# A change to a kernel

A Trainium2 kernel in raw Bass. Each change is traced through the code before it is run; then its result is given, and at the end why.

## The inputs

From the reference program:

~~~python
D_MODEL = 1024
BATCH = 1
SEQ = 256
DEPTH = 2
GRID_W = 64
CTX_LEN = 256
QBLK = 128
ROPE_THETA = 10000.0
EPS = 1e-6
POOL_GROUPS = 4
POOL_CH = 64
POOL_DIM = POOL_GROUPS * POOL_CH
POOL_WINDOWS = (2, 4, 8, 16)
HEAD_DIM = 64
GQA_HEADS = 12
GQA_KV_HEADS = 4
GQA_GROUP = GQA_HEADS // GQA_KV_HEADS
GQA_Q_DIM = GQA_HEADS * HEAD_DIM
GQA_KV_DIM = GQA_KV_HEADS * HEAD_DIM
L0_IN = POOL_DIM + GQA_Q_DIM + 2 * GQA_KV_DIM
L0_MIX = POOL_DIM + GQA_Q_DIM
MLA_HEADS = 8
MLA_NOPE = 64
MLA_ROPE = 32
MLA_QK = MLA_NOPE + MLA_ROPE
MLA_V = 64
MLA_Q_LORA = 384
MLA_KV_LORA = 256
NA_HEADS = 8
NA_HEAD_DIM = 64
NA_DIM = NA_HEADS * NA_HEAD_DIM
NA_ROWS = 8
NA_COLS = 16
L1_IN = MLA_Q_LORA + MLA_KV_LORA + MLA_ROPE + 3 * NA_DIM
L1_MIX = MLA_HEADS * MLA_V + NA_DIM
FFN_DIM = -(-8 * D_MODEL // (3 * 256)) * 256
D_MIX = D_MODEL
GLA_HEADS = 4
GLA_DK = 64
GLA_DV = 128
GLA_QK = GLA_HEADS * GLA_DK
GLA_WIDTH = GLA_HEADS * GLA_DV
GLA_LOWRANK = 16
GLA_TAU = 16.0
GLA_CHUNK = 64
def setup_inputs(seed=0):
    out = dict(first_inputs(seed))
    for name, value in second_inputs(seed + 1).items():
        if name != "x":
            out[name + "_2"] = value
    return out
def setup_inputs(seed=0):
    import zlib
    import numpy as np
    out = dict(_drawn_inputs(seed))
    spreads = {}
    factors = {'l0_norm_mix': 2.675,
     'l0_pool_scale': 2.695,
     'l0_q_gain': 8.0,
     'l0_k_gain': 8.0,
     'l1_norm_mix': 7.551,
     'l1_mla_q_a_gain': 8.0,
     'l1_mla_kv_a_gain': 6.71,
     'l1_mla_q_gain': 8.0,
     'l1_mla_k_gain': 8.0,
     'l1_na_q_gain': 8.0,
     'l1_na_k_gain': 8.0,
     'l1_na_rpb': 8.0,
     'norm1_w_2': 4.784,
     'gla_a_b_2': 4.927,
     'gla_norm_w_2': 8.0,
     'conv_b_2': 30.759,
     'ssd_norm_w_2': 31.259,
     'norm2_w_2': 3.755,
     'final_norm_w_2': 8.113,
     'd_skip_2': 8.0}
    for name, (base, spread) in spreads.items():
        noise = np.random.default_rng([zlib.crc32(name.encode()), seed]).standard_normal(out[name].shape)
        drawn = base * np.exp(spread * noise) if base else spread * noise
        out[name] = jnp.asarray(drawn.astype(out[name].dtype))
    for name, factor in factors.items():
        out[name] = (out[name] * factor).astype(out[name].dtype)
    return out
~~~

## The kernel

This version passes the check below. Parts that the changes do not touch are left out, as marked.

~~~python
import itertools
from contextlib import ExitStack
import numpy as np
import concourse.bass as bass
from concourse import mybir
F32 = mybir.dt.float32
BF16 = mybir.dt.bfloat16
F32R = mybir.dt.float32r
I32 = mybir.dt.int32
ALU = mybir.AluOpType
ACT = mybir.ActivationFunctionType
AX = mybir.AxisListType
D, T, PB = 1024, 256, 128
KD = D // PB
EPS = 1e-6
WC = 384
SLOT, SLOTS = KD * WC, 4
PART = 2 * D
HD = 64
GRID_W, NA_COLS, NA_ROWS = 64, 16, 8
NEG = -1.0e30
CQ, NQ, CKV, KR, NK, NV, L1N = 0, 384, 896, 1152, 1184, 1696, 2208
GQ, GK, GV, GG, GA, SZ, SDT, L2N, CONV = 0, 256, 512, 1024, 1536, 1552, 2064, 2072, 768
F0, F2, NE = 2816, 3584, 8
ROWS = {
    0: dict(qk=(0, 1024)),
    1: dict(qk=(0, 1024), mq=(1024, 768), mk=(1792, 768)),
    2: dict(ab=(0, 256), gn=(256, 128), sn=(384, 512), dtb=(896, 8), alog=(904, 8), dskip=(912, 8),
            fin=(1024, 1024)),
}
ROWW = 2560
COLS, _at = {}, 0
for _n, _w in (("cond", KD * 3), ("ada_b", 4 * 48), ("n_mix", 4 * KD), ("n_ffn", 4 * KD), ("qa", 3),
               ("kva", 2), ("conv_w", 2 * 24), ("conv_b", 2 * 6), ("router", KD * NE), ("pool", 2)):
    COLS[_n] = (_at, _w)
    _at += _w
COLW = _at
PAIRED = (0, 3, 1, 4, 2, 5, 6, 9, 7, 10, 8, 11)
FFNS = ("l0_ffn", "l1_ffn", "ffn2", "moe")
GUESS = 1597463007.0
SQ = ("ident", "tri", "trig", "blkg", "negm", "ones", "iota", "fold")
def chunks(n):
    return [(a, min(WC, n - a)) for a in range(0, n, WC)]
class Signal:
    def __init__(self, nc, ctx, name):
        self.sem = ctx.enter_context(nc.semaphore(name))
        self.base = 0
    def at(self, n):
        return self.base + n
    def done(self, n):
        self.base += n
class Place:
    n = 0
class Signals:
    def __init__(self, sig):
        self.ready = sig("ready")
        self.turned = sig("turned")
        self.evacuated = sig("evacuated")
        self.made = sig("made")
        self.scored = sig("scored")
        self.maxed = sig("maxed")
        self.expd = sig("expd")
        self.p_turned = sig("p_turned")
        self.p_copied = sig("p_copied")
        self.summed = sig("summed")
        self.scaled = sig("scaled")
        self.kq_turned = sig("kq_turned")
        self.kq_kept = sig("kq_kept")
        self.weighted = sig("probs_weighted")
        self.out_kept = sig("out_kept")
        self.up_done = sig("up_done")
        self.silu_done = sig("silu_done")
        self.act_done = sig("act_done")
        self.hop_a = sig("hop_a")
        self.hop_b = sig("hop_b")
        self.hop_c = sig("hop_c")
        self.hop_d = sig("hop_d")
        self.down_done = sig("down_done")
        self.hi_gu = sig("hi_gate_up")
        self.hi_d = sig("hi_down")
        self.prod = sig("product_made")
        self.act_hi = sig("hidden_hi")
        self.ada_rows = sig("ada_rows")
        self.ada_kept = sig("ada_kept")
        self.ada_cols = sig("ada_cols")
        self.ada_out = sig("ada_out")
# ... lines 87 to 92 stand in the diff
class MixSignals:
    def __init__(self, sig):
        self.al_turned, self.al_kept = sig("alpha_turned"), sig("alpha_kept")
        self.la_product, self.la_made, self.softplus = sig("decay_product"), sig("decay_sum"), sig("decay_softplus")
        self.la_final, self.cums, self.decays = sig("decay_log"), sig("decay_cums"), sig("chunk_decays")
        self.decays_kept, self.bb_kept, self.ex_made = sig("chunk_decays_kept"), sig("cum_kept"), sig("rest_made")
        self.exps = sig("gla_exps")
        self.x8_made, self.dt_log, self.da_made = sig("dt_sum"), sig("dt_log"), sig("dt_made")
        self.conv_made, self.xb_made, self.xb_turned = sig("conv_made"), sig("conv_silu"), sig("conv_turned")
        self.xh_kept, self.cum_made, self.cum_kept = sig("x_tokens"), sig("ssd_cums"), sig("ssd_cums_kept")
        self.el_made, self.xdt_made, self.xdt2_made = sig("ssd_exps"), sig("x_dt"), sig("x_dt_rest")
        self.seg_made, self.seg_kept, self.seg_exp = sig("seg_rows"), sig("seg_kept"), sig("seg_exps")
        self.qk_scaled, self.kt_scaled = sig("gla_qk_scaled"), sig("gla_k_rest")
        self.qk_turned, self.qk_kept = sig("gla_qk_turned"), sig("gla_qk_kept")
        self.scored, self.att_made = sig("gla_scored"), sig("gla_masked")
        self.st_made, self.st_kept = sig("gla_chunk_states"), sig("gla_states")
        self.out_made, self.out_squared = sig("gla_out"), sig("gla_out_squared")
        self.cb_made, self.w_made, self.ss_made, self.ss_kept = sig("ssd_cb"), sig("ssd_w"), sig("ssd_state"), sig("ssd_state_kept")
        self.y_made, self.off_made, self.y_gated, self.y_squared = sig("ssd_y"), sig("ssd_y_rest"), sig("ssd_y_gated"), sig("ssd_y_squared")
        self.silus = sig("gate_silus")
    def done(self):
        for s, n in ((self.al_turned, 1), (self.al_kept, 1), (self.la_product, 1), (self.la_made, 1), (self.softplus, 1),
                     (self.la_final, 1), (self.cums, 1), (self.decays, 1), (self.decays_kept, 1), (self.bb_kept, 1),
                     (self.ex_made, 1), (self.exps, 1), (self.x8_made, 1), (self.dt_log, 1), (self.da_made, 1),
                     (self.conv_made, 6), (self.xb_made, 6), (self.xb_turned, 3), (self.xh_kept, 3), (self.cum_made, 1),
                     (self.cum_kept, 1), (self.el_made, 1), (self.xdt_made, 1), (self.xdt2_made, 1), (self.seg_made, 4),
                     (self.seg_kept, 4), (self.seg_exp, 4), (self.qk_scaled, 1), (self.kt_scaled, 1), (self.qk_turned, 4),
                     (self.qk_kept, 4), (self.scored, 2), (self.att_made, 2), (self.st_made, 8), (self.st_kept, 4),
                     (self.out_made, 2), (self.out_squared, 2), (self.cb_made, 1), (self.w_made, 2), (self.ss_made, 1),
                     (self.ss_kept, 1), (self.y_made, 1), (self.off_made, 1), (self.y_gated, 1), (self.y_squared, 1),
                     (self.silus, 1)):
            s.done(n)
class Chain:
    def __init__(self, nc, ctx, name):
        self.sem = ctx.enter_context(nc.semaphore(name))
        self.n = 0
    def __call__(self, eng, ins):
        self.n += 1
        ins.then_inc(self.sem, 1)
        eng.wait_ge(self.sem, self.n)
def program(nc, d, out):
    ctx = ExitStack()
    with ctx:
        build(nc, ctx, d, out)
def build(nc, ctx, d, out):
    offsets = {}
    def sb(name, shape, dt=F32):
        offsets[name] = nc.sbuf_base
        return ctx.enter_context(nc.sbuf_tensor(name, shape, dt))
    def halves_of(name, cols):
        return nc.alloc_sbuf_tensor_at(name + "_halves", [PB, cols], F32R, offset=offsets[name])
    X, XC = sb("x_sb", [PB, 2, D]), sb("ctx_sb", [PB, 2, D])
    XN = sb("normed_or_mix", [PB, 4, D])
    HT = sb("turned", [PB, KD, 512])
    P = sb("projected", [PB, 4 * L1N])
    RING = sb("weights", [PB, SLOTS, SLOT])
    AUX = sb("aux", [PB, 4096])
    EX = sb("extra", [PB, 5120])
    Pb, PT = sb("probs", [PB, 2, 512]), sb("probs_turned", [PB, 2, 512])
    QT, KT = sb("q_turned", [PB, 2, 256]), sb("k_turned", [PB, 2, 512])
    GB = sb("gate_rows", [PB, D])
    ADA = sb("modulations", [PB, 4, 48, 3])
    MA = sb("mod_scale", [PB, 2, KD])
    ROW = sb("row_params", [PB, ROWW])
    COL = sb("column_params", [PB, COLW])
    CS = sb("silu_cond", [PB, KD, 32])
    SQT = sb("square_consts", [PB, len(SQ), PB])
    MKG = sb("gla_mask", [PB, PB], I32)
    ROPE = sb("rope_tables", [PB, 2, 2, 48])
    COUNT = sb("most_tokens", [1, 2], I32)
    SM = sb("small", [PB, 256])
    Z16 = sb("zeros_bf16", [PB, 512], BF16)
    XNR, HTR, PR, EXR = (halves_of(n, c) for n, c in (("normed_or_mix", 4 * D), ("turned", 4 * D), ("projected", 4 * L1N),
                                                      ("extra", 5120)))
    RINGR = halves_of("weights", SLOTS * SLOT)
    PS = ctx.enter_context(nc.psum_tensor("ps", [PB, 8, 512], F32))
    ident, tri, trig, blkg, negm, ones, iota, fold = (SQT[:, i, :] for i in range(len(SQ)))
    def col(name, i=0, n=1):
        a = COLS[name][0] + i
        return COL[:, a:a + n]
# ... lines 173 to 175 left out
    def sig(name):
        return Signal(nc, ctx, name)
    dve_step, act_step = Chain(nc, ctx, "dve_step"), Chain(nc, ctx, "act_step")
# ... lines 179 to 185 left out
    S = Signals(sig)
# ... lines 187 to 206 left out
    for layer in range(2):
        planned(f"w_in{layer}", len(chunks(L2N)) + 2)
        planned("ada", 10, 44 + 10 * layer)
        planned(f"w_out{layer}", len(chunks(D)))
        planned("ffn2" if layer == 0 else "moe", F2 // PB * (1 if layer == 0 else NE))
# ... lines 212 to 297 left out
    ada = ADA[:, :, :, :].rearrange("p l t c -> p (l t) c")
# ... lines 299 to 301 left out
            arrived(pe, a + i)
            if i >= 2:
                pe.wait_ge(S.ada_kept.sem, S.ada_kept.at(i - 1))
            for turn_ in range(KD // strips):
                for j in range(strips):
                    k = turn_ * strips + j
                    mm = pe.matmul(PS[32 * j:32 * (j + 1), 5 + i % 2, 0:WC], CS[:, k, :],
                                   RING[:, (a + i) % SLOTS, k * WC:(k + 1) * WC],
                                   start=(turn_ == 0), stop=(turn_ == KD // strips - 1))
            mm.then_inc(S.ada_rows.sem, 1)
        rows(0)
        for i in range(n):
            if i + 1 < n:
                rows(i + 1)
            if i == 0 and between is not None:
                between()
            if i == n - 1 and ahead is not None:
                ahead()
            pe.wait_ge(S.ada_kept.sem, S.ada_kept.at(i + 1))
            if i >= 1:
                pe.wait_ge(S.ada_out.sem, S.ada_out.at(i))
            for m in range(per):
                t = pe.matmul(PS[:, 7, 4 * m:4 * m + 3], adar[:, i % 2, m * PB:(m + 1) * PB], fold[:, 0:3],
                              start=True, stop=True)
            t.then_inc(S.ada_cols.sem, 1)
    def keep_rows(act, i):
        act.wait_ge(S.ada_rows.sem, S.ada_rows.at(i + 1))
        if i >= 2:
            act.wait_ge(S.ada_cols.sem, S.ada_cols.at(i - 1))
        release(act)
        act.activation(adar[:, i % 2, :], PS[:, 5 + i % 2, 0:WC], ACT.Copy).then_inc(S.ada_kept.sem, 1)
    def keep_cols(act, i):
        c = plan[place.n + i][1]
        act.wait_ge(S.ada_cols.sem, S.ada_cols.at(i + 1))
        act.activation(ada[:, c * per:(c + 1) * per, :],
                       PS[:, 7, 0:4 * per].rearrange("p (m c) -> p m c", c=4)[:, :, 0:3],
                       ACT.Copy).then_inc(S.ada_out.sem, 1)
    def ada_copies(act, i):
        keep_rows(act, i)
        keep_cols(act, i)
    def ada_bias(dve, n):
        c = plan[place.n][1]
        o = ada[:, c * per:(c + n) * per, :]
        dve.wait_ge(S.ada_out.sem, S.ada_out.at(n))
        return dve.tensor_tensor(o, o, col("ada_b", c * per, n * per).unsqueeze(2).broadcast_to([PB, n * per, 3]), ALU.add)
    def ada_done(n):
        place.n += n
        for s in (S.ada_rows, S.ada_kept, S.ada_cols, S.ada_out):
            s.done(n)
    def feed_batch(block, n):
        @block.sync
        def _(sp):
            feed(sp, place.n + SLOTS, place.n + n + SLOTS)
    def rsqrt(dve, r, v, u):
        dve_step(dve, dve.tensor_scalar(r.bitcast(I32), v.bitcast(I32), -0.5, GUESS, ALU.mult, ALU.add))
        dve_step(dve, dve.tensor_scalar(v, v, -0.5, None, ALU.mult))
        for i in range(3):
            dve_step(dve, dve.tensor_tensor(u, r, r, ALU.mult))
            dve_step(dve, dve.tensor_tensor(u, u, v, ALU.mult))
            last = dve.scalar_tensor_tensor(out=r, in0=u, scalar=1.5, in1=r, op0=ALU.add, op1=ALU.mult)
            if i < 2:
                dve_step(dve, last)
        return last
    def gate_products(pe, gates):
        for g, (dst, layer, part, c) in enumerate(gates):
            for k in range(KD):
                mm = pe.matmul(PS[:, 2 * g + k // 4, k % 4 * PB:(k % 4 + 1) * PB],
                               ADA[:, layer, part * KD + k, c:c + 1].broadcast_to([PB, PB]), ident,
                               start=True, stop=True)
            mm.then_inc(S.gate_made.sem, 1)
    def keep_gate(act, g, gates):
        act.wait_ge(S.gate_made.sem, S.gate_made.at(g + 1))
        act.activation(gates[g][0], PS[:, 2 * g:2 * g + 2, :].rearrange("p a n -> p (a n)"),
                       ACT.Copy).then_inc(S.gate_kept.sem, 1)
    def modulate(streams, norm, rows=None, batch=0, gates=(), own=False, begin=(), loads=()):
        bank = lambda k: (k + 2 * len(gates)) % 5
        nb = 2 * len(streams)
        xs = [st[0][:, b, :] for st in streams for b in range(2)]
        r, ss, u = (SM[:, a:a + nb] for a in (16, 8, 20))
        with nc.Block() as block:
# ... lines 382 to 387 stand in the diff
                    act.dma_start(to, at).then_inc(const_in.sem, 16)
                if rows is not None:
                    act.dma_start(ROW[:, :], d["rows"][rows].partition_broadcast(PB)).then_inc(rows_in.sem, 16)
                early = batch - 3 if begin else 0
                for i in range(early):
                    ada_copies(act, i)
                if begin:
                    act.wait_ge(x_in.sem, 32)
                for b in range(0, nb, 2):
                    sq = act.activation(XN[:, b, :], xs[b], ACT.Square, accum_out=SM[:, 8 + b:9 + b])
                sq.then_inc(S.hop_a.sem, 1)
                for i in range(early, min(early + 2, batch)):
                    keep_rows(act, i)
                    if begin:
                        keep_cols(act, i)
                act.wait_ge(S.hop_b.sem, S.hop_b.at(1))
                for b in range(0, nb, 2):
                    act.activation(XN[:, b, :], xs[b], ACT.Copy, scale=SM[:, 16 + b:17 + b]).then_inc(S.ready.sem, 1)
                for g in range(len(gates)):
                    keep_gate(act, g, gates)
                if begin:
                    for i in range(early + 2, batch):
# ... lines 410 to 418 stand in the diff
            def _(pe):
                turns = iter(range(KD))
                def turn_some(n):
                    for k in itertools.islice(turns, n):
                        if k == 0:
                            pe.wait_ge(S.ready.sem, S.ready.at(nb // 2))
                            pe.wait_ge(S.hop_c.sem, S.hop_c.at(nb))
# ... lines 426 to 432 stand in the diff
                if batch:
                    ada_products(pe, batch, between=lambda: gate_products(pe, gates), ahead=lambda: turn_some(5))
                else:
                    gate_products(pe, gates)
                turn_some(KD)
            @block.vector
            def _(dve):
                if begin:
                    dve.wait_ge(x_in.sem, 32)
                for b in range(1, nb, 2):
                    dve_step(dve, dve.tensor_tensor(XN[:, b, :], xs[b], xs[b], ALU.mult))
                    dve_step(dve, dve.reduce_sum(SM[:, 8 + b:9 + b], XN[:, b, :], AX.X))
                dve.wait_ge(S.hop_a.sem, S.hop_a.at(1))
                dve_step(dve, dve.tensor_scalar(ss, ss, 1.0 / D, EPS, ALU.mult, ALU.add))
                rsqrt(dve, r, ss, u).then_inc(S.hop_b.sem, 1)
                dve.wait_ge(S.hop_b.sem, S.hop_b.at(1))
                for b in range(1, nb, 2):
                    dve.tensor_scalar(XN[:, b, :], xs[b], SM[:, 16 + b:17 + b], None, ALU.mult).then_inc(S.hop_c.sem, 2)
# ... lines 451 to 460 stand in the diff
                        kept = dve.tensor_scalar(HT[:, k, o], PS[:, bank(k), o], MA[:, s, k:k + 1],
                                                 ADA[:, layer, part * KD + k, c:c + 1], ALU.mult, ALU.add)
                    kept.then_inc(S.ht_kept.sem, 1)
                if batch and not own:
                    ada_bias(dve, batch)
# ... lines 466 to 472 stand in the diff
        S.hop_a.done(1)
        S.hop_b.done(1)
        if rows is not None:
            rows_in.done(16)
    def turn(src, tiles, nb, dst, scale=None):
        with nc.Block() as block:
            @block.tensor
            def _(pe):
                for k in range(tiles):
                    for b in range(nb):
                        t = pe.transpose(PS[:, k, b * PB:(b + 1) * PB], src(b)[:, k * PB:(k + 1) * PB], ident)
                    t.then_inc(S.turned.sem, 1)
            @block.vector
            def _(dve):
                for k in range(tiles):
                    dve.wait_ge(S.turned.sem, S.turned.at(k + 1))
                    if scale is None:
                        dve.tensor_copy(dst(k), PS[:, k, 0:nb * PB])
                    else:
                        dve.tensor_scalar(dst(k), PS[:, k, 0:nb * PB], scale(k), None, ALU.mult)
        S.turned.done(tiles)
    def linear(src, kt, n, blocks, store):
        a = place.n
        ch = chunks(n)
        jobs = [(i, c0, w, b) for i, (c0, w) in enumerate(ch) for b in blocks(c0)]
        total = len(jobs)
        with nc.Block() as block:
            @block.sync
            def _(sp):
                feed(sp, a + SLOTS, a + len(ch) + SLOTS)
            @block.tensor
            def _(pe):
                for q, (i, c0, w, b) in enumerate(jobs):
                    slot = (a + i) % SLOTS
                    if q == 0 or jobs[q - 1][0] != i:
                        arrived(pe, a + i)
                    if q >= 8:
                        pe.wait_ge(S.evacuated.sem, S.evacuated.at(q - 7))
                    for k in range(kt):
                        mm = pe.matmul(PS[:, q % 8, 0:w], src(k)[:, b * PB:(b + 1) * PB],
                                       RING[:, slot, k * w:(k + 1) * w], start=(k == 0), stop=(k == kt - 1))
                    mm.then_inc(S.made.sem, 1)
            @block.vector
            def _(dve):
                for q, (i, c0, w, b) in enumerate(jobs):
                    dve.wait_ge(S.made.sem, S.made.at(q + 1))
                    if q == len(jobs) - 1 or jobs[q + 1][0] != i:
                        release(dve)
                    store(dve, PS[:, q % 8, 0:w], b, c0, w).then_inc(S.evacuated.sem, 1)
        S.made.done(total)
        S.evacuated.done(total)
        place.n += len(ch)
    def split_linear(toks, h_hi, h_lo, pieces, n, blocks, store, src=None, cols_major=0, beside=None, gates=(), nb=0):
        a, first, per_chunk = place.n, 2 * len(gates), KD // 2
        ch = chunks(n)
        bank = lambda q: (q + first) % 8
        if src is None:
            src = lambda k: PS[:, bank(k), 0:toks]
        units = [[(b, c0, w) for b in blocks(c0)] for c0, w in ch]
        units += [[(None, i * (WC // PB) + m, T) for m in range(WC // PB)] for i in range(cols_major // WC)]
        starts = [sum(len(u) for u in units[:i]) for i in range(len(units) + 1)]
        wide = lambda i: ch[i][1] if i < len(ch) else WC
        total = len(units)
        slot = lambda i: (a + i) % SLOTS
        hi_piece = lambda i, p: pieces[(i * per_chunk + p) % len(pieces)][:, 0:2 * wide(i)]
        raw = lambda ring, i, p: ring[:, slot(i) * SLOT + 2 * p * wide(i):slot(i) * SLOT + 2 * (p + 1) * wide(i)]
        flat = RING[:, :, :].rearrange("p s n -> p (s n)")
        with nc.Block() as block:
            if beside is not None:
                @block.gpsimd
                def _(pool):
                    beside(pool)
            @block.sync
            def _(sp):
                feed(sp, a + SLOTS, a + total + SLOTS)
            @block.tensor
            def _(pe):
                gate_products(pe, gates)
                for k in range(KD if nb else 0):
                    if bank(k) < first:
                        pe.wait_ge(S.gate_kept.sem, S.gate_kept.at(bank(k) // 2 + 1))
                    for b in range(nb):
                        t = pe.transpose(PS[:, bank(k), b * PB:(b + 1) * PB], XN[:, b, k * PB:(k + 1) * PB], ident)
                    t.then_inc(S.turned.sem, 1)
                for i in range(total):
                    for q in range(starts[i], starts[i + 1]):
                        if q < 8 and bank(q) < first:
                            pe.wait_ge(S.gate_kept.sem, S.gate_kept.at(bank(q) // 2 + 1))
# ... lines 561 to 563 left out
                    for k in range(KD):
# ... lines 565 to 570 left out
                        for j, (b, c0, wd) in enumerate(units[i]):
                            o = PS[:, bank(starts[i] + j), 0:wd]
                            if b is None:
                                m = slice(j * PB, (j + 1) * PB)
# ... lines 575 to 577 left out
                            else:
                                t = slice(b * PB, (b + 1) * PB)
# ... lines 580 to 585 left out
            def _(act):
                for g in range(len(gates)):
                    keep_gate(act, g, gates)
                for i in range(total):
                    arrived(act, a + i)
                    for p in range(per_chunk):
# ... lines 592 to 595 left out
                        for k in range(2 * p, 2 * p + 2) if i == 0 else ():
                            if nb:
                                act.wait_ge(S.turned.sem, S.turned.at(k + 1))
                            act.activation(h_hi(k), src(k), ACT.Copy).then_inc(S.h_hi.sem, 1)
            @block.vector
            def _(dve):
# ... lines 602 to 612 left out
                for i in range(total):
# ... lines 614 to 617 left out
                    for j, (b, c0, wd) in enumerate(units[i]):
                        store(dve, PS[:, bank(starts[i] + j), 0:wd], b, c0, wd).then_inc(S.evacuated.sem, 1)
        if nb:
            S.turned.done(KD)
# ... lines 622 to 629 left out
    def add_gated(x):
        def store(dve, ps, b, c0, w):
            t = AUX[:, 3072 + b % 2 * 512:3072 + b % 2 * 512 + w]
            dve_step(dve, dve.tensor_tensor(t, ps, GB[:, c0:c0 + w], ALU.mult))
            return dve.tensor_tensor(x[:, b % 2, c0:c0 + w], x[:, b % 2, c0:c0 + w], t, ALU.add)
# ... lines 635 to 677 left out
    def down_products(pe, j, n, outs, start=False, stop=False):
# ... lines 679 to 682 left out
        for b, banks in outs:
            o = slice(b * PB, (b + 1) * PB)
            for h, bank in enumerate(banks):
                c = slice(h * 512, (h + 1) * 512)
                pe.matmul(PS[:, bank, :], hi[:, o], w_hi[:, c], start=start, stop=False)
                pe.matmul(PS[:, bank, :], hi[:, o], w_lo[:, c], start=False, stop=False)
                mm = pe.matmul(PS[:, bank, :], lo[:, o], w_hi[:, c], start=False, stop=stop)
# ... lines 690 to 716 left out
    def ffn_parts(x, f, o, gates=None, gate=GB):
# ... lines 718 to 721 left out
        h = HT[:, :, o:o + T]
        outs = ((0, (0, 1)), (1, (2, 3)))
        rounds = (n - 2) // SLOTS
        def products(pe):
            for bank in range(4):
                pe.matmul(PS[:, bank, :], Z16[:, 0:PB], Z16[:, :], start=True, stop=False)
# ... lines 728 to 757 left out
        def gating(dve):
# ... lines 759 to 795 left out
            for b in range(2):
                for h_ in range(2):
# ... lines 798 to 801 left out
                    dve.tensor_tensor(xo, xo, t, ALU.add)
# ... lines 803 to 833 left out
    def moe_parts(he_hi, he_lo, put_t, fc):
# ... lines 835 to 839 left out
        def products(pe):
# ... lines 841 to 867 left out
            for bank in range(4):
                pe.matmul(PS[:, bank, :], Z16[:, 0:PB], Z16[:, :], start=True, stop=False)
# ... lines 870 to 877 left out
            for bank in range(4):
                mm = pe.matmul(PS[:, bank, :], Z16[:, 0:PB], Z16[:, :], start=False, stop=True)
            mm.then_inc(expert_out.sem, 1)
            pe.wait_ge(expert_out.sem, 2)
            for b in range(2):
                for k in range(KD):
                    t = pe.transpose(PS[:, 4 + 2 * b + k // 4, k % 4 * PB:(k % 4 + 1) * PB],
                                     HT[:, k // 2, k % 2 * T + b * PB:k % 2 * T + (b + 1) * PB], ident)
# ... lines 886 to 901 left out
        def gating(dve):
# ... lines 903 to 928 left out
            dve.tensor_copy(HT[:, 0:4, :], PS[:, 0:4, :]).then_inc(expert_out.sem, 1)
            dve.wait_ge(expert_out.sem, 3)
            for b in range(2):
                for h in range(2):
# ... lines 933 to 935 left out
                    dve.tensor_tensor(xo, xo, t, ALU.add)
        return products, silus, gating
    def head_norm(jobs, batch=0, pool=None):
        at, spots = 0, []
        for v, *_ in jobs:
            spots.append(slice(at, at + v.shape[1]))
            at += v.shape[1]
        ss, r, u = (SM[:, 32 + 64 * i:32 + 64 * i + at] for i in range(3))
        widths = [(w, [spots[i] for i, job in enumerate(jobs) if job[0].shape[2] == w])
                  for w in sorted({job[0].shape[2] for job in jobs}, reverse=True)]
        with nc.Block() as block:
            if batch:
                feed_batch(block, batch)
                @block.tensor
                def _(pe):
                    if pool is not None:
                        pool[0](pe)
                    ada_products(pe, batch)
            @block.vector
            def _(dve):
                for i, (v, gain, tmp, post) in enumerate(jobs):
# ... lines 957 to 960 left out
                for w, those in widths:
                    c = slice(those[0].start, those[-1].stop)
                    dve_step(dve, dve.tensor_scalar(ss[:, c], ss[:, c], 1.0 / w, EPS, ALU.mult, ALU.add))
                dve_step(dve, rsqrt(dve, r, ss, u))
                for i, (v, gain, tmp, post) in enumerate(jobs):
# ... lines 966 to 973 left out
                if batch:
                    ada_bias(dve, batch)
            @block.scalar
            def _(act):
                if pool is not None:
                    pool[2](act)
                for i, (v, gain, tmp, post) in enumerate(jobs):
# ... lines 981 to 986 left out
                for c in range(batch):
                    ada_copies(act, c)
        S.hop_a.done(len(jobs))
        ada_done(batch)
# ... lines 991 to 993 left out
    def rope(dve, v, b, tab, tmp):
# ... lines 995 to 1006 left out
        dve_step(dve, dve.tensor_tensor(x2, t[2], t[3], ALU.add))
    def attention(pairs, steps, scale, turns, qk_of, v_of, pt_of, out_of, bias_of=None):
        work = [(p, s, b, kb) for p in range(pairs) for s, b, kb in steps]
        n = len(work)
        groups, upto, slots, weighs = [], [], {}, {}
        for p in range(pairs):
            own = turns(p)
            if p == 0:
                slots[-1] = list(range(len(own)))
            else:
                for i in range(len(own)):
                    slots.setdefault((p - 1) * len(steps) * 2 + i, []).append(len(groups) + i)
            groups += own
            upto.append(len(groups))
        for t, (p, s, b, kb) in enumerate(work):
            if b == 1:
                weighs[t] = len(weighs)
        done = len(weighs)
# ... lines 1025 to 1027 left out
        with nc.Block() as block:
            @block.tensor
            def _(pe):
                def turn_slot(slot):
                    for g in slots.get(slot, ()):
# ... lines 1033 to 1036 left out
                        for j, part in enumerate(parts):
                            tr = pe.transpose(PS[0:w, 7, j * PB:(j + 1) * PB], part, ident)
                        tr.then_inc(S.kq_turned.sem, 1)
                def score(t):
                    p, s, b, kb = work[t]
                    pe.wait_ge(S.kq_kept.sem, S.kq_kept.at(upto[p]))
# ... lines 1043 to 1082 left out
            def _(dve):
                def top_of(t, i):
# ... lines 1085 to 1089 left out
                    if bias_of is not None:
                        dve_step(dve, dve.scalar_tensor_tensor(out=sc[:, 0:T], in0=sc[:, 0:T], scalar=scale,
                                                               in1=bias_of(p, i, b), op0=ALU.mult, op1=ALU.add))
                        dve_step(dve, dve.tensor_scalar(sc[:, T:nk], sc[:, T:nk], scale, None, ALU.mult))
                    dve_step(dve, dve.tensor_reduce(m, sc, AX.X, ALU.max))
                    dve.tensor_scalar(nm, m, -1.0 if bias_of is not None else -scale, None,
# ... lines 1096 to 1116 left out
            def _(act):
# ... lines 1118 to 1122 left out
                def exp(t, i):
# ... lines 1124 to 1130 left out
                    act.activation(probs[t % 2][i][:, 0:nk], PS[:, t % 2 * 2 + i, 0:nk], ACT.Exp, bias=small(40, u),
                                   scale=1.0 if bias_of is not None else scale,
# ... lines 1133 to 1160 left out
    ht = lambda k: HT[:, k, :]
# ... lines 1162 to 1170 left out
    modulate([(X, 0, 0, 0), (XC, 0, 0, 1)], col("n_mix", 0, KD), rows=0, batch=6, own=True,
# ... lines 1172 to 1179 left out
    scr = [HT[:, 2 * i:2 * i + 2, :].rearrange("p a b -> p (a b)").rearrange("p (h w) -> p h w", w=HD)
           for i in range(2)]
    rot = HT[:, 4:8, :].rearrange("p a b -> p (a b)")
# ... lines 1183 to 1196 left out
    def pool_scales(dve):
        dve.wait_ge(S.made.sem, S.made.at(5))
        for k in range(2):
            dve.tensor_scalar(HT[:, k, :], PS[:, 4 - 4 * k, :], col("pool", k), None, ALU.mult)
# ... lines 1201 to 1207 left out
    head_norm([(qk[b], gain, scr, (lambda dve, b=b: rope(dve, qk[b], b, 0, rot)) if b < 2 else None)
               for b in range(4)], batch=10, pool=(pool_products, pool_scales, pool_copies, pool_done))
# ... lines 1210 to 1212 left out
    def turns0(p):
        own = []
        if p % 3 == 0:
            own.append(([kv0(p // 3 * 2, j) for j in range(4)], KT[:, p // 3, :]))
        own.append(([p0[:, b, 256 + p * PB:256 + (p + 1) * PB] for b in range(4)], q0[p % 2]))
        return own
# ... lines 1219 to 1222 left out
    attention(6, ((0, 0, 4), (1, 0, 2), (0, 1, 4), (1, 1, 2)), HD ** -0.5, turns0,
              lambda p, i, s: (q0[p % 2][64 * i:64 * (i + 1), s * T:(s + 1) * T], KT[64 * i:64 * (i + 1), p // 3, :]),
              lambda p, i, j: vv0(p // 3 * 2 + i, j), pt0, lambda p, s: HT[:, 2 + p, s * T:(s + 1) * T])
    ctx_gate = EX[:, 0:D]
    def store_both(dve, ps, b, c0, w):
# ... lines 1228 to 1230 left out
        return dve.tensor_tensor(x[:, b % 2, c0:c0 + w], x[:, b % 2, c0:c0 + w], t, ALU.add)
# ... lines 1232 to 1234 left out
    modulate([(X, 0, 3, 0), (XC, 0, 3, 1)], col("n_ffn", 0, KD), batch=3,
# ... lines 1236 to 1241 left out
    modulate([(X, 1, 0, 0), (XC, 1, 0, 1)], col("n_mix", KD, KD), rows=1, batch=3, own=True,
             loads=((AUX[:, :], d["na_bias"]), (EX[:, 4608:5120], d["na_mask"])))
    def mask_bias(pool):
        pool.wait_ge(const_in.sem, 96)
        for h in range(8):
            o = AUX[:, h * 512:(h + 1) * 512]
            pool.tensor_tensor(o, o, EX[:, 4608:5120], ALU.add)
# ... lines 1249 to 1256 left out
    head_norm([(nh(p1[:, b, CQ:CQ + 384], 384), None, two(384, 384), None) for b in range(2)]
# ... lines 1258 to 1260 left out
              + [(nh(p1[:, b, NK:NK + 512], 64), nh(row(1, "qk")[:, 512:1024], 64), two(64, 512), None)
                 for b in range(4)], batch=12)
# ... lines 1263 to 1266 left out
    kvp = HT[:, :, :].rearrange("p a b -> p (a b)").rearrange("p (b n) -> p b n", b=4)
# ... lines 1268 to 1278 left out
    head_norm([(nh(q96[:, b, :], 96), nh(row(1, "mq"), 96), t96,
                (lambda dve, b=b: rope(dve, nh(q96[:, b, :], 96)[:, :, 64:96], b, 32, rot1))) for b in range(2)]
              + [(nh(k96[:, b, :], 96), nh(row(1, "mk"), 96), t96,
                  (lambda dve, b=b: rope(dve, nh(k96[:, b, :], 96)[:, :, 64:96], b, 32, rot1)) if b < 2 else None)
                 for b in range(4)], batch=7)
    bias = AUX[:, :].rearrange("p (h b k) -> p h b k", h=8, b=2)
# ... lines 1285 to 1297 left out
    attention(4, both, HD ** -0.5, turns_na,
              lambda p, i, s: (QT[64 * i:64 * (i + 1), p % 2, :], KT[64 * i:64 * (i + 1), p % 2, :]),
              lambda p, i, j: p1[:, j, NV + (2 * p + i) * HD:NV + (2 * p + i + 1) * HD], pt1,
              lambda p, s: mixT[:, 4 + p, :], bias_of=lambda p, i, b: bias[:, 2 * p + i, b, :])
# ... lines 1302 to 1304 left out
    modulate([(X, 1, 3, 0)], col("n_ffn", KD, KD), batch=3, gates=[(gate_row, 1, 5, 0)])
# ... lines 1306 to 1309 left out
    hx = HT[:, :, :].rearrange("p a b -> p (a b)")
# ... lines 1311 to 1365 left out
    def scan_mixer(layer, batch):
        gn = row(2, "gn").unsqueeze(1).broadcast_to([PB, 4, PB])
        dsk = row(2, "dskip").unsqueeze(2).broadcast_to([PB, 8, 64])
        cw = lambda c, k: col("conv_w", layer * 24 + c * 4 + k)
        with nc.Block() as block:
            feed_batch(block, batch)
            @block.tensor
            def _(pe):
# ... lines 1374 to 1377 left out
                pe.wait_ge(const_in.sem, 112 + 16 * layer)
# ... lines 1379 to 1408 left out
                for h in range(4):
# ... lines 1410 to 1417 left out
                    for i, v in enumerate((qe, ke)):
# ... lines 1419 to 1444 left out
                for odd, h in ((odd, h) for odd in range(2) for h in range(4)):
                    if odd and h == 0:
# ... lines 1447 to 1451 left out
                    for c in ((0, 2), (1,))[odd]:
# ... lines 1453 to 1458 left out
                for b in range(2):
                    for g in range(2):
                        r = slice(g * 64, (g + 1) * 64)
# ... lines 1462 to 1493 left out
                for g in range(2):
                    r = slice(g * 64, (g + 1) * 64)
# ... lines 1496 to 1498 left out
                for i in range(5, batch):
# ... lines 1500 to 1502 left out
            def _(dve):
# ... lines 1504 to 1506 left out
                dve.tensor_tensor(x8, p2[:, :, SDT:SDT + 8], row(2, "dtb").unsqueeze(1).broadcast_to([PB, 2, 8]),
                                  ALU.add).then_inc(M.x8_made.sem, 1)
                def conv(c):
                    dve_step(dve, dve.tensor_scalar(acc[:, c, :], U[:, c, 0:T], cw(c, 0), None, ALU.mult))
                    for k in range(1, 4):
                        ins = dve.scalar_tensor_tensor(out=acc[:, c, :], in0=U[:, c, k:k + T], scalar=cw(c, k),
                                                       in1=acc[:, c, :], op0=ALU.mult, op1=ALU.add)
# ... lines 1514 to 1519 left out
                dve.tensor_tensor(la[:, :, :], PS[:, 1, :].rearrange("p (b n) -> p b n", b=2), ab,
                                  ALU.add).then_inc(M.la_made.sem, 1)
# ... lines 1522 to 1527 left out
                dve_step(dve, dve.scalar_tensor_tensor(out=dt, in0=x8, scalar=0.0, in1=t8bv, op0=ALU.max, op1=ALU.add))
# ... lines 1529 to 1551 left out
                for u in range(4):
                    b, g = u // 2, u % 2
                    dve.wait_ge(M.seg_made.sem, M.seg_made.at(u + 1))
                    for h in range(4):
                        ins = dve.scalar_tensor_tensor(out=seg[:, u, h, :], in0=PS[:, 5 + u % 2, h * PB:(h + 1) * PB],
                                                       scalar=cum[:, b, 4 * g + h:4 * g + h + 1], in1=negm,
                                                       op0=ALU.subtract, op1=ALU.add)
# ... lines 1559 to 1568 left out
                for h in range(4):
                    dve.wait_ge(M.st_made.sem, M.st_made.at(4 + h + 1))
                    dve_step(dve, dve.tensor_copy(st[:, h, 0, :], PS[0:64, 2 + h, 0:PB]))
                    for c in (1, 2):
                        ins = dve.scalar_tensor_tensor(
                            out=st[:, h, c, :], in0=st[:, h, c - 1, :], scalar=dec[:, c * 4 + h:c * 4 + h + 1],
                            in1=PS[0:64, 2 + h, c * PB:(c + 1) * PB], op0=ALU.mult, op1=ALU.add)
# ... lines 1576 to 1592 left out
                dve_step(dve, dve.tensor_scalar(g_ss, g_ss, 1.0 / PB, EPS, ALU.mult, ALU.add))
# ... lines 1594 to 1609 left out
                for b in range(2):
                    dve_step(dve, dve.tensor_tensor(y[:, b, :], y[:, b, :], PS[:, 4 + b, :], ALU.add))
                dve_step(dve, dve.tensor_tensor(y[:, 1, :], y[:, 1, :], off, ALU.add))
                dve.tensor_tensor(y[:, :, :], y[:, :, :], zs[:, :, :], ALU.mult).then_inc(M.y_gated.sem, 1)
                dve.wait_ge(M.y_squared.sem, M.y_squared.at(1))
                dve_step(dve, dve.tensor_scalar(y_ss, y_ss, 1.0 / 512, EPS, ALU.mult, ALU.add))
# ... lines 1616 to 1619 left out
                ada_bias(dve, batch)
            @block.scalar
            def _(act):
# ... lines 1623 to 1627 left out
                act_step(act, act.activation(t8, t8, ACT.Exp, scale=-1.0))
                act.wait_ge(M.la_made.sem, M.la_made.at(1))
                act_step(act, act.activation(bb[:, :, :], la[:, :, :], ACT.Abs))
                act_step(act, act.activation(eb[:, :, :], bb[:, :, :], ACT.Exp, scale=-1.0))
                act.activation(enb[:, :, :], eb[:, :, :], ACT.Ln, bias=ONEC).then_inc(M.softplus.sem, 1)
                act.activation(t8b, t8, ACT.Ln, bias=ONEC).then_inc(M.dt_log.sem, 1)
                ada_row_kept(act, 0)
                for c in range(6):
                    act.wait_ge(M.conv_made.sem, M.conv_made.at(c + 1))
                    act.activation(XB[:, c, :], acc[:, c, :], ACT.Silu,
                                   bias=col("conv_b", layer * 6 + c)).then_inc(M.xb_made.sem, 1)
# ... lines 1639 to 1642 left out
                act.activation(enb[:, :, :], bb[:, :, :], ACT.Exp, scale=-1.0)
# ... lines 1644 to 1670 left out
                for i in range(5, batch - 2):
# ... lines 1672 to 1679 left out
                for i in range(batch - 2, batch):
# ... lines 1681 to 1683 left out
        ada_done(batch)
    for layer in range(2):
        lay = 2 + layer
        modulate([(X, lay, 0, 2)], col("n_mix", lay * KD, KD), rows=2 + layer, loads=((aw, d["gla_a_w"][layer]),))
# ... lines 1688 to 1695 left out
        split_linear(T, own_tokens(XNR), own_tokens(HTR), pieces_of(EXR, 0), L2N, lambda c0: range(2), store2,
                     src=lambda k: HT[:, k, 0:T], cols_major=CONV)
        scan_mixer(layer, 10)
        split_linear(T, lambda k: XNR[:, 2 * D + k * T:2 * D + (k + 1) * T], own_tokens(HTR), pieces_of(PR, 0), D,
                     lambda c0: range(2), add_gated(X), gates=[(gate_row, lay, 2, 2)], nb=2)
        checkpoint(nc, f"s{layer}_mix", X)
        modulate([(X, lay, 3, 2)], col("n_ffn", lay * KD, KD), gates=[(gate_row, lay, 5, 2)])
        if layer == 0:
# ... lines 1704 to 1718 left out
        with nc.Block() as block:
            @block.tensor
            def _(pe):
                for b in range(2):
                    for k in range(KD):
                        mm = pe.matmul(PS[:, 0, b * NE:(b + 1) * NE], HT[:, k, b * PB:(b + 1) * PB],
                                       col("router", k * NE, NE), start=(k == 0), stop=(k == KD - 1))
                mm.then_inc(S.made.sem, 1)
                for b in range(2):
                    for k in range(KD):
                        t = pe.transpose(PS[:, 4 + 2 * b + k // 4, k % 4 * PB:(k % 4 + 1) * PB],
                                         HT[:, k, b * PB:(b + 1) * PB], ident)
                t.then_inc(S.turned.sem, 1)
# ... lines 1732 to 1738 left out
            def _(dve):
# ... lines 1740 to 1743 left out
                for m, i, hot in ((m1, i1, h1), (m2, i2, h2)):
                    step(dve.tensor_reduce(m, lg, AX.X, ALU.max))
                    step(dve.tensor_tensor(ix, lg, bc(m), ALU.is_lt))
                    step(dve.scalar_tensor_tensor(out=ix, in0=ix, scalar=100.0, in1=it, op0=ALU.mult, op1=ALU.add))
                    step(dve.tensor_reduce(i, ix, AX.X, ALU.min))
                    step(dve.tensor_tensor(hot, it, bc(i), ALU.is_equal))
                    if m is m1:
                        step(dve.scalar_tensor_tensor(out=lg, in0=hot, scalar=-3.0e38, in1=lg, op0=ALU.mult,
                                                      op1=ALU.add))
                dve.tensor_tensor(sel, h1, h2, ALU.add).then_inc(S.ready.sem, 1)
                dve.tensor_tensor(pd, m2, m1, ALU.subtract).then_inc(S.hop_a.sem, 1)
                dve.wait_ge(S.hop_b.sem, S.hop_b.at(1))
                step(dve.tensor_scalar(m1, pd, 1.0, None, ALU.add))
# ... lines 1757 to 1760 left out
                step(dve.tensor_tensor(gates, h1, h2, ALU.add))
                dve.wait_ge(S.made.sem, S.made.at(2))
                step(dve.tensor_scalar(pos, PS[:, 0, 0:2 * NE].rearrange("p (b e) -> p b e", b=2), -1.0, None, ALU.add))
# ... lines 1764 to 1772 left out
            def _(act):
                act.wait_ge(S.turned.sem, S.turned.at(1))
# ... lines 1775 to 1779 left out
        for s in (S.ready, S.hop_a, S.hop_b, S.turned):
            s.done(1)
        with nc.Block() as block:
            @block.tensor
            def _(pe):
# ... lines 1785 to 1788 left out
                t.then_inc(S.turned.sem, 1)
# ... lines 1790 to 1803 left out
                mm.then_inc(S.turned.sem, 1)
            @block.vector
            def _(dve):
                for q in range(2 * KD):
                    k, half = q // 2, q % 2
                    dve.wait_ge(S.made.sem, S.made.at(q + 1))
                    e4 = slice(4 * half, 4 * half + 4)
# ... lines 1811 to 1814 left out
            def _(act):
                act.wait_ge(S.turned.sem, S.turned.at(1))
# ... lines 1817 to 1819 left out
                act.wait_ge(S.turned.sem, S.turned.at(2))
                for i in range(4):
                    act.activation(gate_all[:, 2 * i:2 * i + 2, :].rearrange("p e t -> p (e t)"), PS[:, i, :], ACT.Copy)
        S.turned.done(2)
# ... lines 1824 to 1859 left out
    with nc.Block() as block:
# ... lines 1861 to 1864 left out
        def _(dve):
# ... lines 1866 to 1868 left out
            dve_step(dve, dve.tensor_scalar(SM[:, 8:10], SM[:, 8:10], 1.0 / D, EPS, ALU.mult, ALU.add))
# ... lines 1870 to 1881 left out
def packed(w, cols=None):
# ... lines 1883 to 1885 left out
    for i, (a, c) in enumerate(chunks(n)):
        out[i, :, :kt * c] = w[:, a:a + c].reshape(kt, PB, c).transpose(1, 0, 2).reshape(PB, kt * c)
    return out
def packed_ffn(wg, wu, wd):
    f = wg.shape[1] // PB
    out = np.empty((f, PB, 3, D), wg.dtype)
    for i, w in enumerate((wg, wu)):
# ... lines 1893 to 1897 left out
def constants():
# ... lines 1899 to 1901 left out
    for g, w in enumerate((2, 4, 8, 16)):
# ... lines 1903 to 1913 left out
    for b in range(2):
        tok = b * PB + np.arange(PB)
        for at, d in ((0, 32), (32, 16)):
            inv = (f(10000.0) ** (-np.arange(d // 2, dtype=f) * f(2.0) / f(d))).astype(f)
            for a, pos in enumerate((tok // GRID_W, tok % GRID_W)):
                ang = pos.astype(f)[:, None] * inv[None]
                s = slice(at + a * d // 2, at + (a + 1) * d // 2)
# ... lines 1921 to 1973 left out
        at, w = ROWS[kind][name]
# ... lines 1975 to 1996 left out
~~~

## The check

Each version is built for the chip and then run in the instruction-level simulator with its race detector on. The run must end, and the outputs must be finite and agree with the reference within bounds. A version can fail by a data race, a semaphore race, a deadlock, NaN or inf, wrong values, a read of memory that it has not written, or a refusal by the build. The simulator fills memory that was never written with NaN and refuses most reads of bytes that still belong to an earlier tile.

## Change 1, to the kernel above

~~~diff
--- before.py
+++ after.py
@@ -87,6 +87,8 @@
         self.gate_made = sig("gate_row_made")
         self.gate_kept = sig("gate_row_kept")
         self.ht_kept = sig("turned_kept")
+        self.ht_odd = sig("turned_odd_kept")
+        self.scales = sig("modulation_scales")
         self.w_hi, self.w_lo = sig("weight_hi"), sig("weight_lo")
         self.h_hi, self.h_lo = sig("input_hi"), sig("input_lo")
         self.piece_used = sig("weight_piece_used")
@@ -382,6 +384,17 @@
             feed_batch(block, batch)
             @block.scalar
             def _(act):
+                odd = iter(range(1, KD, 2))
+                def keep_odd(act, upto):
+                    for k in itertools.takewhile(lambda k: k < upto, odd):
+                        if k == 1:
+                            act.wait_ge(S.scales.sem, S.scales.at(1))
+                        act.wait_ge(S.turned.sem, S.turned.at(k + 1))
+                        for s, (_, layer, part, c) in enumerate(streams):
+                            o = slice(s * 256, s * 256 + 256)
+                            kept = act.activation(HT[:, k, o], PS[:, bank(k), o], ACT.Identity, scale=MA[:, s, k:k + 1],
+                                                  bias=ADA[:, layer, part * KD + k, c:c + 1])
+                        kept.then_inc(S.ht_odd.sem, 1)
                 for to, at, sem in begin:
                     act.dma_start(to, d[at]).then_inc(sem.sem, 16)
                 for to, at in loads:
@@ -410,9 +423,12 @@
                         ada_copies(act, i)
                 else:
                     for i in range(batch):
+                        if i == batch - 1 and not own:
+                            keep_odd(act, 5)
                         keep_cols(act, i)
                         if i + 2 < batch:
                             keep_rows(act, i + 2)
+                keep_odd(act, KD)
                 if rows is not None:
                     act.wait_ge(rows_in.sem, rows_in.at(16))
             @block.tensor
@@ -426,7 +442,8 @@
                         if k < 5 and bank(k) < 2 * len(gates):
                             pe.wait_ge(S.gate_kept.sem, S.gate_kept.at(bank(k) // 2 + 1))
                         if k >= 5:
-                            pe.wait_ge(S.ht_kept.sem, S.ht_kept.at(k - 4))
+                            kept = S.ht_odd if (k - 5) % 2 else S.ht_kept
+                            pe.wait_ge(kept.sem, kept.at((k - 5) // 2 + 1))
                         for b in range(nb):
                             t = pe.transpose(PS[:, bank(k), b * PB:(b + 1) * PB], XN[:, b, k * PB:(k + 1) * PB], ident)
                         t.then_inc(S.turned.sem, 1)
@@ -451,10 +468,12 @@
                 if own:
                     dve_step(dve, ada_bias(dve, batch))
                 for s, (_, layer, part, c) in enumerate(streams):
-                    dve_step(dve, dve.scalar_tensor_tensor(
+                    scale = dve.scalar_tensor_tensor(
                         out=MA[:, s, :], in0=ADA[:, layer, (part + 1) * KD:(part + 2) * KD, c], scalar=1.0,
-                        in1=norm, op0=ALU.add, op1=ALU.mult))
-                for k in range(KD):
+                        in1=norm, op0=ALU.add, op1=ALU.mult)
+                scale.then_inc(S.scales.sem, 1)
+                dve.wait_ge(S.scales.sem, S.scales.at(1))
+                for k in range(0, KD, 2):
                     dve.wait_ge(S.turned.sem, S.turned.at(k + 1))
                     for s, (_, layer, part, c) in enumerate(streams):
                         o = slice(s * 256, s * 256 + 256)
@@ -466,7 +485,9 @@
         S.ready.done(nb // 2)
         S.hop_c.done(nb)
         S.turned.done(KD)
-        S.ht_kept.done(KD)
+        S.ht_kept.done(KD // 2)
+        S.ht_odd.done(KD // 2)
+        S.scales.done(1)
         S.gate_made.done(len(gates))
         S.gate_kept.done(len(gates))
         ada_done(batch)
~~~

### Trace

1. Hunks in order.
   - `Signals` gains `ht_odd` and `scales`.
   - The scalar block of `modulate` gains the iterator `odd` and `keep_odd`, which reads `PS[:, bank(k), o]`, `MA` and `ADA`, and writes `HT[:, k, o]`.
   - `keep_odd(act, 5)` goes before the last `keep_cols` when there is no `begin` and no `own`. `keep_odd(act, KD)` goes after the ADA work.
   - The PE wait for k >= 5 now picks `ht_odd` or `ht_kept`.
   - The vector block replaces its chained steps on `MA` by one `scales` increment and wait, and keeps only even k.
   - The bookkeeping adds KD // 2 = 4 to each of `ht_kept` and `ht_odd`, and 1 to `scales`.

2. New semaphores. Both come from `sig`, which builds a `Signal` with base 0. `S` is built before `modulate` is called, so the names exist.

3. Operands of the new activation. ScalarE reads fp32 PSUM and writes fp32 SBUF. Scale `MA[:, s, k:k + 1]` and bias `ADA[..., c:c + 1]` are [128,1] pointer operands, which the Trainium skill allows on an ACTIVATE. The value is in*scale + bias, the same as the vector mult and add. Legal and equivalent.

4. Are `MA` and `ADA` ready for ACT? `scale.then_inc(S.scales.sem, 1)` sits on the last stream's instruction. VectorE is a strict FIFO queue, and the first stream's write precedes it. With `own`, `dve_step(dve, ada_bias(dve, batch))` completes earlier still. ACT waits `S.scales.at(1)` before k = 1, and later ks follow on the same queue. DVE also waits for `scales` before it reads `MA`. This is ordered.

5. The PE waits, run by hand. `bank(k) = (k + 2g) % 5`.
   - k = 5 reuses the bank of k = 0: (5-5) % 2 = 0, so `ht_kept.at(1)`, the keep of k = 0.
   - k = 6 reuses the bank of k = 1: odd, so `ht_odd.at(1)`, the keep of k = 1.
   - k = 7 reuses the bank of k = 2: `ht_kept.at(2)`, the keep of k = 2.
   
   With exact bases each wait names the right keep.

6. Does the early `keep_odd(act, 5)` deadlock with PE for batch = 3? ACT does rows 0 and 1, the gates, cols 0, rows 2, cols 1, and then at i = 2 waits `turned.at(2)` and `turned.at(4)`. PE at i = n - 1 = 2 calls `ahead()`, that is `turn_some(5)`, before it waits `ada_kept.at(3)`. It needs `ready`, `hop_c` and `gate_kept`, all produced earlier. Turns 0..4 need no keep. ADA uses banks 5, 6 and 7 and the turns use 0..4. PE then makes cols 2 and ACT keeps them. No cycle.

7. Which ks does `keep_odd` visit? The line is `for k in itertools.takewhile(lambda k: k < upto, odd)` over the shared iterator `odd = iter(range(1, KD, 2))`, which is 1, 3, 5, 7.
   - Call 1, upto = 5: 1 passes, 3 passes, then `takewhile` draws 5 to test it, the test fails, and the loop ends. The 5 has been taken from `odd`.
   - Call 2, upto = 8: the next element is 7; it passes, then the iterator ends.
   
   The visited set is {1, 3, 7}. k = 5 is skipped whenever both calls run. `turn_some` uses `islice`, which draws only what it yields, so PE does turn k = 5.

8. Does anything else write `HT[:, 5, :]`? The vector loop is `range(0, KD, 2)`: 0, 2, 4, 6. So PE transposes k = 5 into its bank and no engine evacuates it. Where both calls run, columns 640..767 of the normalised input are missing from `HT`.

9. Where do both calls run? The condition is nonzero batch, no `begin`, `own` false. The call `modulate([(X, 1, 3, 0)], col("n_ffn", KD, KD), batch=3, gates=[(gate_row, 1, 5, 0)])` is printed whole and meets it. The layer 0 `n_ffn` call with batch = 3 starts the same way; its remaining arguments are left out. The `own=True` calls and those with batch 0 make only the last call and visit 1, 3, 5, 7.

10. Does the missing increment hang anything? A faulty call raises `ht_odd` by 3 while `done(KD // 2)` adds 4, so later bases run ahead by one, or by two if both FFN calls are faulty.
    - Deficit 1: `ht_odd.at(1)` at k = 6 needs two odd keeps, k = 1 and 3, both turned before k = 6. In a second faulty call they are kept by the early call.
    - Deficit 2, as in the later modulates with batch 0: three keeps are needed, k = 1, 3 and 5. k = 5 is turned ahead of the k = 6 wait and needs only `ht_kept.at(1)`, so ACT keeps it and the value is met.
    
    `ht_kept` stays exact at four. The waits become stricter, never looser, so no deadlock follows and the reuse of bank 1 stays ordered.

11. Does the omission give a race or a semaphore race? The unread bank is only rewritten later by PE or in later blocks. `ht_odd` is raised by ACT alone, in program order. Neither arises here.

12. Is `HT[:, 5, :]` unwritten memory, hence NaN? `HT` is one fixed buffer, and the first modulate takes the `begin` or `own` route, so it writes all eight ks. Attention in layer 0 writes `HT[:, 2 + p, ...]`, which for p = 3 is `HT[:, 5, :]`. Layer 1 views all of `HT` as `kvp`. The bytes hold old activations, with no tile ownership to trip. They are most likely finite; the later layer 1 writers are partly left out.

13. Effect: the FFN input of layer 1, certainly, takes one of eight contraction blocks from stale data. The result is added into `X` and carried to the output through the later layers. An eighth of the features replaced by unrelated values is far more than rounding.

14. Weighing. The ordering of banks, scales and ADA holds, and the shifted `ht_odd` base is absorbed by the turns already issued. The certain fault is the element k = 5 swallowed by `takewhile` between the two `keep_odd` calls, which leaves `HT[:, 5, :]` stale. NaN is less likely because the buffer has been fully written before. The forecast is a run that ends with finite but wrong values.

Verdict before the run: it gives wrong values (chance of passing: 3 in 100).

### Result

The version read memory that it had not written, or went out of bounds.

~~~text
RuntimeError: Attempt to read data for sbuf tensor turned (id: 9) accessed memory that's potentially conflicting with
  - turned_halves_50 (line 145, 
~~~

## Trying a fix

Step 7 found it: `takewhile` swallows k = 5, so step 8's `HT[:, 5, :]` stays stale. `turned` (id 9) is `HT`; `turned_halves_50` is an alias from `halves_of`, whose return is line 145. The cut message hides the reader. The cure must draw only visited elements.

~~~diff
--- before.py
+++ after.py
@@ -386,6 +386,6 @@
             def _(act):
                 odd = iter(range(1, KD, 2))
-                def keep_odd(act, upto):
-                    for k in itertools.takewhile(lambda k: k < upto, odd):
+                def keep_odd(act, n):
+                    for k in itertools.islice(odd, n):
                         if k == 1:
                             act.wait_ge(S.scales.sem, S.scales.at(1))
@@ -425,5 +425,5 @@
                     for i in range(batch):
                         if i == batch - 1 and not own:
-                            keep_odd(act, 5)
+                            keep_odd(act, 2)
                         keep_cols(act, i)
                         if i + 2 < batch:
~~~

`islice` takes 1 and 3 in the early call, and the last call takes 5 and 7, so every `HT[:, k, :]` is rewritten and `ht_odd` rises by the four that `done(KD // 2)` adds. The early call still needs only turns that `turn_some(5)` issues, so no cycle appears. No semaphore or memory is added. The remaining risk is a second fault, hidden by this early stop, in the left-out lines. Chance of passing: 90 in 100.

The patched version passed the check.

The pass confirms that drawing only the visited elements removes the refused read, and with it the shortfall of `ht_odd` against `done(KD // 2)`. It does not show which instruction read the bytes, and the patched version was not run on a chip. The patch cures the fault and gives up nothing of the change: the early keeps of 1 and 3 stay. No other printed loop draws an element it discards.

## Why change 1 failed

The rule that decides the case is the checker's: most reads of bytes that still belong to an earlier tensor are refused. In a faulty call block 5 is still owned under the other name, `HTR`. The reader is likely the FFN after a faulty `modulate`, and the earlier owner a `split_linear` that stored its low halves in `HTR`; that call's lines before the FFN are left out.

In the kernel before the change, the loop over all of `range(KD)` rewrote every block through `HT` first, and that protected these lines.

By the code a chip would be harmed too: it would multiply stale data as one of eight blocks (not run).

The trace in hindsight. Steps 7 to 9 found the true cause, and the passing run of the patched version bears them out. Step 12 went wrong: it said the bytes have "no tile ownership to trip" because `HT` is one fixed buffer. `halves_of` makes a second tensor, `HTR`, over those bytes, and the printed `split_linear(T, own_tokens(XNR), own_tokens(HTR), ...)` shows the alias in use. Step 12 listed writers only under `HT`, such as `HT[:, 2 + p, ...]`, and never asked under which name block 5 was last written. That question pointed to a refused read ahead of wrong values, although the exact `HTR` write before the FFN is not printed.

Step 13 traced wrong values through to the output; the refusal comes before any comparison. Step 14 repeated the error. Step 10's deficit count holds on the printed lines.

To carry over. When a loop is split over a shared Python iterator, list what each call draws as well as what it yields, since `takewhile` consumes the element that ends it. If a buffer block is then left unwritten, check every alias over its bytes and the name of its last writer before forecasting merely stale values.
